# A change to a kernel

A Trainium2 kernel in Tile for eight cores. Each change is traced through the code before it is run; then its result is given, and at the end why.

## The inputs

From the reference program:

~~~python
D_MODEL = 1024
BATCH = 1
SEQ = 256
DEPTH = 1
MEM_LEN = 256
D_RNN = D_MODEL
LRU_HEADS = 16
LRU_HEAD_DIM = D_RNN // LRU_HEADS
LRU_CONV = 4
LRU_C = 8.0
D_CONV = D_MODEL
CONF_KERNEL = 31
N_BRANCH = 2
D_IN = 2 * D_RNN + 2 * D_CONV + N_BRANCH * D_MODEL
XA_HEADS = 4
XA_HEAD_DIM = D_MODEL // XA_HEADS
N_EXPERTS = 32
TOP_K = 4
D_EXPERT = D_MODEL
SWIGLU_ALPHA = 1.702
SWIGLU_LIMIT = 7.0
MOE_BLOCK = 256
NORM_EPS = 1e-5
kernel_name = "hybrid_rglru_conformer_xattn_moe_encoder"
~~~

The reference program's inputs, by name, type and shape, before any split over the cores:

~~~text
x: bfloat16 [1, 256, 1024]
mem: bfloat16 [1, 256, 1024]
norm_mix_g: bfloat16 [1, 1024]
w_in: bfloat16 [1, 1024, 6144]
b_branch_gate: bfloat16 [1, 2, 1024]
lru_conv_w: bfloat16 [1, 4, 1024]
lru_conv_b: bfloat16 [1, 1024]
lru_w_a: bfloat16 [1, 2, 16, 64, 64]
lru_b_a: bfloat16 [1, 2, 1024]
lru_w_i: bfloat16 [1, 2, 16, 64, 64]
lru_b_i: bfloat16 [1, 2, 1024]
lru_lambda: bfloat16 [1, 2, 1024]
w_rnn_out: bfloat16 [1, 1024, 1024]
conf_dw_w: bfloat16 [1, 31, 1024]
conf_dw_b: bfloat16 [1, 1024]
conf_ln_g: bfloat16 [1, 1024]
conf_ln_b: bfloat16 [1, 1024]
w_conf_out: bfloat16 [1, 1024, 1024]
w_out: bfloat16 [1, 1024, 1024]
norm_xa_g: bfloat16 [1, 1024]
norm_mem_g: bfloat16 [1, 1024]
xa_w_q: bfloat16 [1, 1024, 1024]
xa_w_kv: bfloat16 [1, 1024, 2048]
xa_w_o: bfloat16 [1, 1024, 1024]
norm_ffn_g: bfloat16 [1, 1024]
router_w: bfloat16 [1, 1024, 32]
router_b: bfloat16 [1, 32]
exp_w_up: bfloat16 [1, 32, 1024, 2048]
exp_b_up: bfloat16 [1, 32, 2048]
exp_w_down: bfloat16 [1, 32, 1024, 1024]
exp_b_down: bfloat16 [1, 32, 1024]
final_norm_g: bfloat16 [1024]
~~~

## The kernel

This version passes the check below.

~~~python
import concourse.bass as bass
from concourse import mybir
BF = mybir.dt.bfloat16
F32 = mybir.dt.float32
I32 = mybir.dt.int32
AF = mybir.ActivationFunctionType
ALU = mybir.AluOpType
AX = mybir.AxisListType
ALL = ("core_a", "core_b", "hbm")
RG = [list(range(8))]
EPS = 1e-5
DEBUG = ""
NRING = 6
SLOT = 4096
NTMP = 10
CAP = 64
def input_shard_spec():
    col = (None, None, ALL)
    return {
        "b_branch_gate": col,
        "lru_conv_w": col,
        "lru_conv_b": (None, ALL),
        "lru_w_a": (None, None, ALL, None, None),
        "lru_b_a": col,
        "lru_w_i": (None, None, ALL, None, None),
        "lru_b_i": col,
        "lru_lambda": col,
        "w_rnn_out": col,
        "conf_dw_w": col,
        "conf_dw_b": (None, ALL),
        "conf_ln_g": (None, ALL),
        "conf_ln_b": (None, ALL),
        "w_conf_out": col,
        "w_out": col,
        "norm_xa_g": (None, ALL),
        "xa_w_q": (None, None, ("core_a", "core_b")),
        "xa_w_o": col,
        "norm_ffn_g": (None, ALL),
        "router_w": (None, ALL, None),
        "exp_w_up": (None, ALL, None, None),
        "exp_b_up": (None, ALL, None),
        "exp_w_down": (None, ALL, None, None),
        "exp_b_down": (None, ALL, None),
        "final_norm_g": (ALL,),
    }
def kernel(tc, ins, outs):
    nc = tc.nc
    V, S, G, T = nc.vector, nc.scalar, nc.gpsimd, nc.tensor
    out = outs[0]
    def dep(a, b):
        tc.add_manual_dep(
            a.ins, b.ins.name,
            mybir.DependencyInfo(mybir.DependencyClass.Sync, mybir.DependencyReason.DATA),
            reason="bounded load queue")
    with tc.sbuf_pool(name="cst", bufs=1) as cp, tc.sbuf_pool(name="tmp", bufs=NTMP) as tp, tc.sbuf_pool(name="big", bufs=1) as bp:
        names = [0]
        def sb(shape, dt=F32, pool=cp):
            names[0] += 1
            return pool.tile(shape, dt, name=f"t{names[0]}")
        def tmp(shape, dt=F32):
            return tp.tile(shape, dt, name="tmp")
        def at(off, shape, dt=BF):
            names[0] += 1
            return bp.tile(shape, dt, name=f"b{names[0]}", offset=int(off))
        BX = 0
        M1 = [24832 + i * SLOT for i in range(9)]
        M2 = [24832 + (9 + i) * SLOT for i in range(7)]
        M3 = [24832 + (16 + i) * SLOT for i in range(4)]
        RS = [24832 + (20 + i) * SLOT for i in range(NRING)]
        M4 = [24832 + (20 + NRING + i) * SLOT for i in range(3)]
        st_sb, stg = sb([128, 4]), sb([128, 8, 4])
        yr, yrg = sb([128, 512], BF), at(M3[0], [128, 8, 512])
        sl, slg = [sb([128, 256], BF) for _ in range(2)], [at(M3[2 + a], [128, 8, 256]) for a in range(2)]
        x2p, x2g = [sb([128, 97]) for _ in range(2)], [sb([128, 8, 97]) for _ in range(2)]
        rec = [sb([128, 8, 128], BF) for _ in range(2)]
        x3p, x3g = [sb([128, 65]) for _ in range(2)], [sb([128, 8, 65]) for _ in range(2)]
        mgo, oo = ([sb([128, 256], BF) for _ in range(2)] for _ in range(2))
        x1p = at(BX + 20512, [128, 4, 2, 129], F32)
        ident = sb([128, 128], BF)
        G.memset(ident[:], 0.0)
        G.affine_select(out=ident[:], in_=ident[:], compare_op=ALU.not_equal, fill=1.0, base=0,
                        pattern=[[-1, 128]], channel_multiplier=1)
        mhalf = sb([128, 4])
        V.memset(mhalf[:], -0.5)
        pid = nc.sync.partition_id()
        xt = at(M1[3], [128, 2, 1024])
        nc.sync.dma_start(out=xt[:], in_=ins["x"][0].rearrange("(a p) f -> p a f", p=128))
        R0, R1, R2 = sb([8, 128], BF), sb([50, 128], BF), sb([7, 128], BF)
        row = {}
        n = 0
        for nm, ap, cnt, eng in (
            ("gmix", ins["norm_mix_g"][0].rearrange("(k p) -> k p", p=128), 8, R0),
            ("dw", ins["conf_dw_w"][0], 31, R1),
            ("cw", ins["lru_conv_w"][0], 4, R1), ("cb", ins["lru_conv_b"][:, :], 1, R1),
            ("lam", ins["lru_lambda"][0], 2, R1), ("ba", ins["lru_b_a"][0], 2, R1), ("bi", ins["lru_b_i"][0], 2, R1),
            ("gmem", ins["norm_mem_g"][0].rearrange("(k p) -> k p", p=128), 8, R1),
            ("db", ins["conf_dw_b"][:, :], 1, 0), ("lg", ins["conf_ln_g"][:, :], 1, 0),
            ("lb", ins["conf_ln_b"][:, :], 1, 0), ("bg", ins["b_branch_gate"][0], 2, 0),
            ("gxa", ins["norm_xa_g"][:, :], 1, 0), ("gff", ins["norm_ffn_g"][:, :], 1, 0),
        ):
            n = {"dw": 8, "db": 60}.get(nm, n)
            row[nm] = (n, cnt, ap)
            if eng:
                n0 = n - (0 if eng is R0 else 8)
                (G if nm in ("lam", "ba", "bi", "gmem") else S).dma_start(out=eng[n0:n0 + cnt, :], in_=ap)
            if nm == "cb":
                S.activation(sb([128, 1])[:], mhalf[:, 0:1], AF.Tanh)
            n += cnt
        def small(*nms):
            for nm in nms:
                n, c, ap = row[nm]
                nc.sync.dma_start(out=R2[n - 60:n - 60 + c, :], in_=ap)
        wbd = at(M1[6] + 8960, [128, 4, 128])
        G.memset(wbd[:], 0.0)
        def gatew(gi, nm):
            for h in range(2):
                nc.sync.dma_start(
                    out=wbd[h * 64:(h + 1) * 64, gi:gi + 2, h * 64:(h + 1) * 64],
                    in_=ins[nm][0, :, h].rearrange("z i j -> i z j"))
        wi = at(M1[0], [128, 6, 8, 128])
        wv_in = ins["w_in"][0].rearrange("(k p) (s f) -> p s k f", p=128, s=6)
        def load_wi(s):
            nc.sync.dma_start(out=wi[:, s], in_=wv_in[:, s, :, bass.ds(pid * 128, 128)])
        load_wi(3)
        load_wi(2)
        gatew(0, "lru_w_a")
        load_wi(0)
        gatew(2, "lru_w_i")
        memt = at(M2[0], [128, 2, 1024])
        nc.sync.dma_start(out=memt[:], in_=ins["mem"][0].rearrange("(a p) f -> p a f", p=128))
        load_wi(1)
        small("db", "lg")
        load_wi(4)
        small("lb", "bg")
        load_wi(5)
        small("gxa", "gff")
        def colw(nm, off, rows="(p k) f -> p k f"):
            t = at(off, [128, 8, 128])
            nc.sync.dma_start(out=t[:], in_=ins[nm][0].rearrange(rows, p=128))
            return t
        rw, rbr, fgr, bup, bdn = sb([128, 32], BF), sb([1, 32], BF), sb([1, 128], BF), sb([64, 128], BF), sb([4, 1024], BF)
        wrnn = colw("w_rnn_out", M2[3])
        nc.sync.dma_start(out=rw[:], in_=ins["router_w"][0])
        kvv = ins["xa_w_kv"][0].rearrange("(k p) f -> p k f", p=128)
        wk, wv, wq = at(M2[5], [128, 8, 256]), at(M4[0], [128, 8, 256]), at(M2[6], [128, 8, 256])
        nc.sync.dma_start(out=wk[:], in_=kvv[:, :, bass.ds((pid // 2) * 256, 256)])
        nc.sync.dma_start(out=rbr[:], in_=ins["router_b"][:, :])
        nc.sync.dma_start(out=wv[:], in_=kvv[:, :, bass.ds((pid // 2) * 256 + 1024, 256)])
        nc.sync.dma_start(out=fgr[:], in_=ins["final_norm_g"][:].rearrange("(o f) -> o f", o=1))
        wcf = colw("w_conf_out", M2[3] + 2048)
        nc.sync.dma_start(out=bup[:], in_=ins["exp_b_up"][0].rearrange("e (f p) -> (e f) p", p=128))
        wout = colw("w_out", M2[4])
        nc.sync.dma_start(out=bdn[:], in_=ins["exp_b_down"][0])
        nc.sync.dma_start(out=wq[:], in_=ins["xa_w_q"][0].rearrange("(k p) f -> p k f", p=128))
        wo = colw("xa_w_o", M2[4] + 2048, "(k p) f -> p k f")
        order = RS + [M1[6], M1[7], M1[8]] + M1[0:6] + [M2[0]] + M3 + [M2[3], M2[5], M2[6], M2[1], M2[2]] + M4 + [M2[4]]
        sched = [("u", 0), ("u", 1), ("d", 0), ("u", 2), ("d", 1), ("u", 3), ("d", 2), ("d", 3)]
        bank = {"u": [[] for _ in range(4)], "d": [[] for _ in range(4)]}
        srcs = []
        for kind, e in sched:
            for k in range(8 if kind == "u" else 4):
                if kind == "u":
                    src = ins["exp_w_up"][0, e, k * 128:(k + 1) * 128, :]
                    srcs.append((kind, e, [src[:, 0:1024], src[:, 1024:2048]]))
                else:
                    src = ins["exp_w_down"][0, e, k * 256:(k + 1) * 256, :]
                    srcs.append((kind, e, [src[0:128, :], src[128:256, :]]))
        done, freed = [0], [0]
        def halves_to(n_, ins_=None):
            while done[0] < min(n_, 2 * len(srcs)):
                i, h = divmod(done[0], 2)
                kind, e, src = srcs[i]
                if h == 0:
                    bank[kind][e].append(at(order[i % len(order)], [128, 2, 1024]))
                d = nc.sync.dma_start(out=bank[kind][e][-1][:, h], in_=src[h])
                if ins_ is not None:
                    dep(d, ins_)
                done[0] += 1
        def burst(n_, ins_=None):
            halves_to(min(done[0] + n_, 2 * len(order)), ins_)
        def used():
            freed[0] += 1
            halves_to(2 * (freed[0] + len(order)))
        burst(11)
        identf = sb([128, 128])
        V.tensor_copy(identf[:], ident[:])
        tri = sb([128, 128], BF)
        G.memset(tri[:], 1.0)
        G.affine_select(out=tri[:], in_=tri[:], compare_op=ALU.is_ge, fill=0.0, base=0,
                        pattern=[[1, 128]], channel_multiplier=-1)
        io_i = sb([128, CAP], I32)
        G.iota(io_i[:], pattern=[[1, CAP]], base=1, channel_multiplier=0)
        onesb = sb([128, 128], BF)
        V.memset(onesb[:], 1.0)
        onesf = sb([128, 128])
        V.memset(onesf[:], 1.0)
        iot = sb([128, CAP], BF)
        V.tensor_copy(iot[:], io_i[:])
        vpad = sb([128, 2, 286], BF)
        V.memset(vpad[:], 0.0)
        xpad = sb([128, 2, 259], BF)
        V.memset(xpad[:], 0.0)
        mg, og = ([at(M + a * SLOT, [128, 8, 256]) for a in range(2)] for M in (BX, BX + 8192))
        x1g = at(BX + 16384, [128, 8, 129], F32)
        cc_cm = tc.collective(replica_groups=RG, sems=15,
                              shared_outs=[t[:] for t in (stg, yrg, *slg, *mg, x1g, *og, *x2g, *rec, *x3g)])
        cc = cc_cm.__enter__()
        sem = list(cc.sems)
        H = [slice(a * 128, (a + 1) * 128) for a in range(2)]
        def split(dst, src):
            S.copy(dst[:, 0], src)
            return V.tensor_tensor(dst[:, 1], src, dst[:, 0], op=ALU.subtract)
        DEAL = "R (j k) f -> S (R j) k f"
        def gather(dst, src, pattern="R p f -> S p R f"):
            s = sem.pop()
            dst = dst[:]
            inc = cc.remote_dma_broadcast_einops(dst, src[:], remote_sem=s, repeat=pattern, sizes={"k": 8} if pattern is DEAL else None)
            cc.wait_inc(s, inc, acquire=[dst])
        def pow_m05(dst, src, n_):
            G.tensor_tensor(dst, src, mhalf[:, 0:n_], op=ALU.pow)
        def rstd_of(ss, n_=2):
            t = sb([128, n_])
            r = sb([128, n_])
            V.tensor_scalar(t[:], ss, 1.0 / 1024, EPS, op0=ALU.mult, op1=ALU.add)
            pow_m05(r[:], t[:], n_)
            return r
        fin_dbg = []
        psU_cm = tc.psum_pool(name="psU", bufs=1)
        pu2 = psU_cm.__enter__()
        psA_cm = tc.psum_pool(name="psA", bufs=6)
        pp = psA_cm.__enter__()
        def ps(shape, dt=F32):
            return pp.tile(shape, dt, name="ps")
        def mm(o, l, r, i, n_):
            T.matmul(o, l, r, start=(i == 0), stop=(i == n_ - 1))
        wrm = sb([128, 512], BF)
        V.memset(wrm[:], 0.0)
        pw = ps([128, 512])
        vec = sb([128, 96])
        def rows(R, n, lo):
            p = ps([128, n], BF)
            T.transpose(p[:], R[:], ident[0:n, 0:n])
            V.tensor_copy(vec[:, lo:lo + n], p[:])
        def vc(nm, i=0, w=1):
            return vec[:, row[nm][0] + i:row[nm][0] + i + w]
        hvec = sb([128, 96])
        def hv(nm, i=0, w=1):
            return hvec[:, row[nm][0] + i:row[nm][0] + i + w]
        vecb, hident, dg = sb([128, 64], BF), sb([128, 128], BF), at(M1[6], [128, 35, 128])
        sp, ch, nch = sb([128, 2]), sb([128, 2]), sb([128, 2])
        bro, rwf = sb([128, 160]), sb([128, 32])
        rb, fg = bro[:, 0:32], bro[:, 32:160]
        def prep_vectors():
            V.tensor_scalar(hident[:], ident[:], 0.5, None, op0=ALU.mult)
            V.tensor_copy(vecb[:, 0:58], vec[:, 0:58])
            V.tensor_scalar(hvec[:, 0:58], vec[:, 0:58], 0.5, None, op0=ALU.mult)
            d0 = row["dw"][0] + 16
            G.tensor_tensor(dg[:, 16:31], hident[:].unsqueeze(1).to_broadcast([128, 15, 128]),
                            vecb[:, d0:d0 + 15].unsqueeze(2).to_broadcast([128, 15, 128]), op=ALU.mult)
        def taps(js):
            for j in js:
                V.tensor_scalar(dg[:, j], hident[:], vc("dw", j), None, op0=ALU.mult)
        def taps4():
            V.tensor_tensor(dg[:, 31:35], identf[:].unsqueeze(1).to_broadcast([128, 4, 128]),
                            vc("cw", 0, 4).unsqueeze(2).to_broadcast([128, 4, 128]), op=ALU.mult)
        def prep_lambda():
            u0, u1, u2, u3 = sb([128, 2]), sb([128, 2]), sb([128, 2]), sb([128, 2])
            V.tensor_scalar(u0[:], vc("lam", 0, 2), -1.0, None, op0=ALU.mult)
            V.tensor_tensor(u0[:], u0[:], vc("lam", 0, 2), op=ALU.max)
            S.activation(u1[:], u0[:], AF.Exp, scale=-1.0)
            yield
            V.tensor_scalar(u2[:], u1[:], 1.0, None, op0=ALU.add)
            S.activation(u3[:], u2[:], AF.Ln)
            yield
            V.tensor_scalar(u0[:], u2[:], -1.0, None, op0=ALU.add)
            V.tensor_tensor(u0[:], u1[:], u0[:], op=ALU.subtract)
            V.reciprocal(u2[:], u2[:])
            V.tensor_tensor(u0[:], u0[:], u2[:], op=ALU.mult)
            V.tensor_tensor(u3[:], u3[:], u0[:], op=ALU.add)
            V.tensor_scalar(u0[:], vc("lam", 0, 2), -1.0, 0.0, op0=ALU.mult, op1=ALU.max)
            V.tensor_tensor(sp[:], u0[:], u3[:], op=ALU.add)
            V.tensor_scalar(ch[:], sp[:], -4.0, None, op0=ALU.mult)
            V.tensor_scalar(nch[:], sp[:], 4.0, None, op0=ALU.mult)
            yield
        def prep_rows():
            pb = ps([128, 160])
            T.matmul(pb[:, 0:32], onesb[0:1, :], rbr[:], start=True, stop=True)
            T.matmul(pb[:, 32:160], onesb[0:1, :], fgr[:], start=True, stop=True)
            V.tensor_copy(bro[:], pb[:])
            V.tensor_copy(rwf[:], rw[:])
        def norm_stats(src):
            ss = sb([128, 2])
            junk, jv = tmp([128, 1024], BF), tmp([128, 1024], BF)
            V.tensor_tensor_reduce(out=jv[:], in0=src[:, 1], in1=src[:, 1], scale=1.0, scalar=0.0, op0=ALU.mult, op1=ALU.add, accum_out=ss[:, 1:2])
            S.activation(junk[:], src[:, 0], AF.Square, accum_out=ss[:, 0:1])
            return ss
        def norm_T(src, bs):
            pq = {b: ps([128, 2, 256], BF) for b in bs}
            for b in bs:
                for i in range(2):
                    for a in range(2):
                        k = 2 * b + i
                        T.transpose(pq[b][:, i, a * 128:(a + 1) * 128], src[:, a, k * 128:(k + 1) * 128], ident[:])
            return pq
        def norm_split(pq, gname, o):
            for b in pq:
                for i in range(2):
                    S.activation(o[:, 2 * b + i, 0], pq[b][:, i], AF.Copy, scale=vc(gname, 2 * b + i))
                for i in range(2):
                    kk = 2 * b + i
                    V.scalar_tensor_tensor(o[:, kk, 1], pq[b][:, i], vc(gname, kk), o[:, kk, 0], op0=ALU.mult, op1=ALU.subtract)
        def bcast_rows(cols):
            w = cols.shape[1]
            p = ps([128, w * 128])
            for j in range(w):
                T.matmul(p[:, j * 128:(j + 1) * 128], cols[:, j:j + 1].to_broadcast([128, 128]), identf[:], start=True, stop=True)
            return p
        ET = mybir.EngineType
        order_cm = tc.manual_schedule(engines={ET.PE, ET.DVE, ET.Activation, ET.Pool})
        order_cm.__enter__()
        pidv = nc.vector.partition_id()
        ssx = norm_stats(xt)
        hT = at(M1[4], [128, 8, 2, 256])
        def warm(n):
            p = pu2.tile([128, 512], F32, name="pu")
            for _ in range(n):
                T.matmul(p[:], wrm[:, 0:128], wrm[:], start=True, stop=True)
        warm(4)
        ph = norm_T(xt, range(4))
        rows(R0, 8, 0)
        warm(4)
        xo = sb([128, 2, 128], BF)
        V.tensor_copy(xo[:], xt[:, :, bass.ds(pidv * 128, 128)])
        pxo = ps([128, 256], BF)
        for a in range(2):
            T.transpose(pxo[:, H[a]], xo[:, a], ident[:])
        xT = sb([128, 256])
        S.copy(xT[:], pxo[:])
        rows(R1, 50, 8)
        rx = rstd_of(ssx[:])
        prep_vectors()
        norm_split(ph, "gmix", hT)
        lam_steps = prep_lambda()
        next(lam_steps)
        rbc = sb([128, 256])
        def zacc(p, s, lo=0, hi=16):
            for i in range(lo, hi):
                mm(p[:], wi[:, s, i // 2], hT[:, i // 2, i % 2], i, 16)
        def zout(p):
            o = tmp([128, 256])
            V.tensor_tensor(o[:], p[:], rbc[:], op=ALU.mult)
            return o
        pzg = ps([128, 256])
        zacc(pzg, 3)
        prb = bcast_rows(rx)
        next(lam_steps)
        S.copy(rbc[:], prb[:])
        taps(range(0, 6))
        zg = zout(pzg)
        pzv = ps([128, 256])
        zacc(pzv, 2)
        thg = tmp([128, 256])
        S.activation(thg[:], zg[:], AF.Tanh, scale=0.5)
        taps(range(6, 14))
        zv = zout(pzv)
        vf = tmp([128, 256])
        V.scalar_tensor_tensor(vf[:], thg[:], 1.0, zv[:], op0=ALU.add, op1=ALU.mult)
        pzr = ps([128, 256])
        zacc(pzr, 0)
        split(vpad[:, :, 15:271], vf[:])
        taps(range(14, 16))
        taps4()
        next(lam_steps)
        zr = zout(pzr)
        split(xpad[:, :, 2:258], zr[:])
        pc, pxc = ps([128, 256]), ps([128, 256])
        xc, xcs = sb([128, 256]), sb([128, 2, 256], BF)
        def conv(lo, hi):
            for j in range(lo, hi):
                mm(pc[:], dg[:, j // 2], vpad[:, j % 2, j // 2:j // 2 + 256], j, 62)
        mT = at(M2[1], [128, 8, 2, 256])
        norm_split(norm_T(memt, (0, 1)), "gmem", mT)
        conv(0, 16)
        for i in range(8):
            mm(pxc[:], dg[:, 31 + i // 2], xpad[:, i % 2, i // 2:i // 2 + 256], i, 8)
        V.tensor_scalar(xc[:], pxc[:], vc("cb"), None, op0=ALU.add)
        split(xcs, xc[:])
        conv(16, 26)
        pr, pi = ps([128, 2, 256]), ps([128, 2, 256])
        for pz, w0 in ((pr, 0), (pi, 2)):
            for z in range(2):
                for q in range(2):
                    mm(pz[:, z], wbd[:, w0 + z], xcs[:, q], q, 2)
        rows(R2, 7, 60)
        V.tensor_scalar(hvec[:, 60:67], vec[:, 60:67], 0.5, None, op0=ALU.mult)
        conv(26, 62)
        ssm = sb([128, 2])
        mjunk = tmp([128, 1024], BF)
        V.tensor_tensor_reduce(out=mjunk[:], in0=memt[:, 0], in1=memt[:, 0], scale=1.0, scalar=0.0, op0=ALU.mult, op1=ALU.add, accum_out=ssm[:, 0:1])
        thr, thi = tmp([128, 2, 256]), tmp([128, 2, 256])
        av, qv = tmp([128, 2, 256]), tmp([128, 2, 256])
        for z in range(2):
            S.activation(thr[:, z], pr[:, z], AF.Tanh, scale=0.5, bias=hv("ba", z))
        for z in range(2):
            S.activation(av[:, z], thr[:, z], AF.Exp, scale=ch[:, z:z + 1], bias=ch[:, z:z + 1])
        for z in range(2):
            S.activation(qv[:, z], thr[:, z], AF.Tanh, scale=nch[:, z:z + 1], bias=nch[:, z:z + 1])
        for z in range(2):
            S.activation(thi[:, z], pi[:, z], AF.Tanh, scale=0.5, bias=hv("bi", z))
        a2, uu = tmp([128, 2, 256]), tmp([128, 2, 256])
        V.tensor_tensor(a2[:], av[:], av[:], op=ALU.mult)
        V.scalar_tensor_tensor(a2[:], a2[:], 1.0, qv[:], op0=ALU.add, op1=ALU.mult)
        S.activation(a2[:], a2[:], AF.Sqrt)
        for z in range(2):
            V.scalar_tensor_tensor(uu[:, z], thi[:, z], 1.0, xc[:], op0=ALU.add, op1=ALU.mult)
        V.scalar_tensor_tensor(uu[:], uu[:], 0.5, a2[:], op0=ALU.mult, op1=ALU.mult)
        hf, hb = tmp([128, 256]), tmp([128, 258])
        c2 = at(M4[1] + 2048, [128, 2, 256], F32)
        V.tensor_scalar(c2[:, 0], pc[:], vc("db"), None, op0=ALU.add)
        S.activation(c2[:, 1], c2[:, 0], AF.Square)
        S.activation(sb([128, 1])[:], mhalf[:, 0:1], AF.Tanh)
        V.tensor_tensor_scan(hf[:], av[:, 0], uu[:, 0], 0.0, op0=ALU.mult, op1=ALU.add)
        pmem = norm_T(memt, (2, 3))
        pst = ps([128, 4])
        for a in range(2):
            for q in range(2):
                T.matmul(pst[:, 2 * q + a:2 * q + a + 1], c2[:, q, a * 128:(a + 1) * 128], onesf[:, 0:1], start=True, stop=True)
        sent = V.tensor_copy(st_sb[:], pst[:])
        gather(stg, st_sb)
        burst(8, sent)
        pzgr = ps([128, 256])
        zacc(pzgr, 1)
        V.tensor_tensor_scan(hb[:, 256:0:-1], av[:, 1, ::-1], uu[:, 1, ::-1], 0.0, op0=ALU.mult, op1=ALU.add)
        G.tensor_tensor(hf[:], hf[:], hb[:, 1:257], op=ALU.add)
        norm_split(pmem, "gmem", mT)
        S.activation(mjunk[:], memt[:, 1], AF.Square, accum_out=ssm[:, 1:2])
        zgr = zout(pzgr)
        mr = rstd_of(ssm[:])
        tg0, tg1 = (at(M4[2] + 2048 + i * 1024, [128, 256], F32) for i in range(2))
        pz0, pz1 = ps([128, 256]), ps([128, 256])
        zacc(pz0, 4)
        tot = sb([128, 4])
        mv, ab, mq = sb([128, 4]), sb([128, 4]), sb([128, 2])
        sg, tg, ge = tmp([128, 256]), tmp([128, 256]), tmp([128, 256])
        S.activation(sg[:], zgr[:], AF.Square)
        V.tensor_reduce(tot[:], stg[:].rearrange("p r s -> p s r"), axis=AX.X, op=ALU.add)
        V.tensor_scalar(mv[:], tot[:], 1.0 / 1024, None, op0=ALU.mult)
        V.tensor_scalar(sg[:], sg[:], 0.044715, 1.0, op0=ALU.mult, op1=ALU.add)
        V.tensor_tensor(mq[:], mv[:, 0:2], mv[:, 0:2], op=ALU.mult)
        V.tensor_tensor(sg[:], sg[:], zgr[:], op=ALU.mult)
        V.tensor_tensor(mq[:], mv[:, 2:4], mq[:], op=ALU.subtract)
        V.tensor_scalar(mq[:], mq[:], 0.0, EPS, op0=ALU.max, op1=ALU.add)
        pow_m05(ab[:, 0:2], mq[:], 2)
        S.activation(tg[:], sg[:], AF.Tanh, scale=0.7978845608028654)
        V.scalar_tensor_tensor(ge[:], tg[:], 1.0, zgr[:], op0=ALU.add, op1=ALU.mult)
        V.scalar_tensor_tensor(ab[:, 2:4], mv[:, 0:2], -1.0, ab[:, 0:2], op0=ALU.mult, op1=ALU.mult)
        V.scalar_tensor_tensor(hf[:], ge[:], 0.5, hf[:], op0=ALU.mult, op1=ALU.mult)
        sent = split(yr[:].rearrange("p (h t) -> p h t", h=2), hf[:])
        gather(yrg, yr, DEAL)
        KT, Vm, mbs = at(M4[1], [128, 2, 256], F32), at(M4[2], [128, 2, 256], F32), sb([128, 256])
        def keys(p, dt, lo, hi):
            for k in range(lo, hi):
                mm(p[:], wk[:, k // 2, dt * 128:(dt + 1) * 128], mT[:, k // 2, k % 2], k, 16)
        def values(mt):
            p = ps([128, 256])
            for k in range(16):
                mm(p[:], mT[:, k // 2, k % 2, mt * 128:(mt + 1) * 128], wv[:, k // 2], k, 16)
            return p
        def vout(mt, p):
            S.mul(Vm[:, mt], p[:], mr[:, mt:mt + 1])
        mbc = bcast_rows(mr)
        S.copy(mbs[:], mbc[:])
        pk = [ps([128, 256])]
        keys(pk[0], 0, 0, 8)
        pab = bcast_rows(ab)
        keys(pk[0], 0, 8, 16)
        zacc(pz1, 5)
        cn, thn = tmp([128, 256]), tmp([128, 256])
        V.tensor_tensor(cn[:], c2[:, 0], pab[:, 0:256], op=ALU.mult)
        V.tensor_tensor(cn[:], cn[:], pab[:, 256:512], op=ALU.add)
        S.activation(thn[:], cn[:], AF.Tanh, scale=hv("lg"), bias=hv("lb"))
        V.tensor_scalar(cn[:], cn[:], hv("lg"), hv("lb"), op0=ALU.mult, op1=ALU.add)
        for a in range(2):
            V.scalar_tensor_tensor(cn[:, H[a]], thn[:, H[a]], 1.0, cn[:, H[a]], op0=ALU.add, op1=ALU.mult)
            sent = split(sl[a][:].rearrange("p (h t) -> p h t", h=2), cn[:, H[a]])
            gather(slg[a], sl[a], DEAL)
        burst(3, sent)
        z0 = zout(pz0)
        S.activation(tg0[:], z0[:], AF.Tanh, scale=0.5, bias=hv("bg", 0))
        z1 = zout(pz1)
        S.activation(tg1[:], z1[:], AF.Tanh, scale=0.5, bias=hv("bg", 1))
        V.tensor_tensor(KT[:, 0], pk[0][:], mbs[:], op=ALU.mult)
        def mm2(o, w, x, a=None):
            for k in range(16):
                c = (k % 2) * 256 if a is None else (k % 2) * 128
                mm(o[:], w[:, k // 2], x[:, k // 2, c:c + (256 if a is None else 128)], k, 16)
        pya = ps([128, 256])
        mm2(pya, wrnn, yrg)
        V.scalar_tensor_tensor(tg0[:], tg0[:], 1.0, pya[:], op0=ALU.add, op1=ALU.mult)
        def merge(a):
            p = ps([128, 128])
            mm2(p, wcf, slg[a], a)
            V.scalar_tensor_tensor(tg1[:, H[a]], tg1[:, H[a]], 1.0, p[:], op0=ALU.add, op1=ALU.mult)
            V.tensor_tensor(tg0[:, H[a]], tg0[:, H[a]], tg1[:, H[a]], op=ALU.add)
            sent = split(mgo[a][:].rearrange("p (h t) -> p h t", h=2), tg0[:, H[a]])
            gather(mg[a], mgo[a], DEAL)
            return sent
        merge(0)
        sent = merge(1)
        burst(6, sent)
        pk.append(ps([128, 256]))
        keys(pk[1], 1, 0, 16)
        V.tensor_tensor(KT[:, 1], pk[1][:], mbs[:], op=ALU.mult)
        x1T, x1s, sq1 = sb([128, 256]), tmp([128, 256]), tmp([128, 256])
        for a in range(2):
            p = ps([128, 128])
            mm2(p, wout, mg[a], a)
            V.scalar_tensor_tensor(x1T[:, H[a]], p[:], 0.5, xT[:, H[a]], op0=ALU.mult, op1=ALU.add)
            S.activation(sq1[:, H[a]], x1T[:, H[a]], AF.Square)
            V.tensor_scalar(x1s[:, H[a]], x1T[:, H[a]], vc("gxa"), None, op0=ALU.mult)
            hi, lo = (x1p[:, :, a, h * 64:h * 64 + 64].bitcast(BF) for h in range(2))
            xs = x1s[:, H[a]].unsqueeze(1).to_broadcast([128, 4, 128])
            S.copy(hi, xs)
            V.tensor_tensor(lo, xs, hi, op=ALU.subtract)
            pss = ps([128, 1])
            T.matmul(pss[:], sq1[:, H[a]], onesf[:, 0:1], start=True, stop=True)
            sent = V.tensor_copy(x1p[:, :, a, 128], pss[:].to_broadcast([128, 4]))
        s_ = sem.pop()
        inc = cc.remote_dma_broadcast_einops(x1g[:], x1p[:].rearrange("p j a c -> p (j a) c"), remote_sem=s_, rearrange="R p S c -> S p R c")
        cc.wait_inc(s_, inc, acquire=[x1g[:]])
        burst(12, sent)
        vout(0, values(0))
        q_t, PT, Pf = sb([128, 2, 128]), sb([128, 2, 128]), tmp([128, 256])
        prep_rows()
        mx, nb, sm, ri, t1, sc1 = (sb([128, 1]) for _ in range(6))
        dri = sb([128, 128])
        V.tensor_reduce(t1[:], x1g[:, :, 128:129].rearrange("p r s -> p s r"), axis=AX.X, op=ALU.add)
        rs1 = rstd_of(t1[:], 1)
        V.tensor_scalar(sc1[:], rs1[:], 1.0 / 16, None, op0=ALU.mult)
        pq = [ps([128, 128]) for _ in range(2)]
        for dt in range(2):
            for k in range(16):
                mm(pq[dt][:], wq[:, k // 2, dt * 128:(dt + 1) * 128],
                   x1g[:, k // 2, (k % 2) * 64:(k % 2) * 64 + 64].bitcast(BF), k, 16)
            (S.copy if dt else V.tensor_copy)(q_t[:, dt], pq[dt][:])
        psc = ps([128, 256])
        for dt in range(2):
            mm(psc[:], q_t[:, dt], KT[:, dt], dt, 2)
        pv1 = values(1)
        V.tensor_reduce(mx[:], psc[:], axis=AX.X, op=ALU.max)
        V.scalar_tensor_tensor(nb[:], mx[:], -1.0, sc1[:], op0=ALU.mult, op1=ALU.mult)
        S.activation(Pf[:], psc[:], AF.Exp, scale=sc1[:], bias=nb[:], accum_out=sm[:])
        vout(1, pv1)
        V.reciprocal(ri[:], sm[:])
        V.tensor_scalar(dri[:], identf[:], ri[:], None, op0=ALU.mult)
        ppt = [ps([128, 128]) for _ in range(2)]
        for mt in range(2):
            T.matmul(ppt[mt][:], Pf[:, mt * 128:(mt + 1) * 128], dri[:], start=True, stop=True)
            (S.copy if mt else V.tensor_copy)(PT[:, mt], ppt[mt][:])
        for dt in range(2):
            po = ps([128, 128])
            for mt in range(2):
                mm(po[:], Vm[:, mt, dt * 128:(dt + 1) * 128], PT[:, mt], mt, 2)
            sent = split(oo[dt][:].rearrange("p (h t) -> p h t", h=2), po[:])
            gather(og[dt], oo[dt])
        burst(5, sent)
        warm(7)
        pw_ = [ps([128, 128]) for _ in range(2)]
        for dt in range(2):
            for a in range(2):
                for j in range(8):
                    mm(pw_[a][:], wo[:, j // 2 * 2 + dt], og[dt][:, j // 2 * 2 + a, (j % 2) * 128:(j % 2) * 128 + 128], dt * 8 + j, 16)
        x2T, xgf, xgb, sq2 = sb([128, 256]), tmp([128, 256]), sb([128, 256], BF), tmp([128, 256])
        for a in range(2):
            V.tensor_tensor(x2T[:, H[a]], pw_[a][:], x1T[:, H[a]], op=ALU.add)
            V.tensor_scalar(xgf[:, H[a]], x2T[:, H[a]], vc("gff"), None, op0=ALU.mult)
            S.activation(sq2[:, H[a]], x2T[:, H[a]], AF.Square)
            S.activation(xgb[:, H[a]], x2T[:, H[a]], AF.Copy, scale=vc("gff"))
            pxl, ptx = ps([128, 33]), ps([128, 128], BF)
            T.matmul(pxl[:, 0:32], xgf[:, H[a]], rwf[:], start=True, stop=True)
            T.matmul(pxl[:, 32:33], sq2[:, H[a]], onesf[:, 0:1], start=True, stop=True)
            T.transpose(ptx[:], xgb[:, H[a]], ident[:])
            V.tensor_copy(x2p[a][:, 64:97], pxl[:])
            sent = V.tensor_copy(x2p[a][:, 0:64].bitcast(BF), ptx[:])
            gather(x2g[a], x2p[a])
        burst(2 * len(order), sent)
        pxt = ps([128, 2, 128])
        for a in range(2):
            T.transpose(pxt[:, a], x2T[:, H[a]], identf[:])
        x2tok = sb([128, 2, 128])
        S.copy(x2tok[:], pxt[:])
        lgt, m8, msk, ex = sb([128, 2, 32]), sb([128, 2, 8]), sb([128, 2, 32]), sb([128, 2, 32])
        nm, es, ei, rs2 = sb([128, 2]), sb([128, 2]), sb([128, 2]), [None] * 2
        gate, mo, gatef = sb([128, 2, 4], BF), sb([128, 2, 4], BF), sb([128, 2, 4])
        posm = sb([128, 2, 4])
        Sel, SelW = at(BX + 16384, [128, 2, 4, CAP]), at(BX + 17408, [128, 2, 4, CAP])
        hg = at(BX, [128, 8, 4 * CAP])
        pgat = [ps([128, 2, 4 * CAP]) for _ in range(4)]
        def route(a):
            s2, t2 = sb([128, 1]), sb([128, 32])
            V.tensor_reduce(s2[:], x2g[a][:, :, 96:97].rearrange("p r s -> p s r"), axis=AX.X, op=ALU.add)
            rs2[a] = rstd_of(s2[:], 1)
            V.tensor_reduce(t2[:], x2g[a][:, :, 64:96].rearrange("p r s -> p s r"), axis=AX.X, op=ALU.add)
            V.scalar_tensor_tensor(lgt[:, a], t2[:], rs2[a][:], rb, op0=ALU.mult, op1=ALU.add)
            V.max(m8[:, a], lgt[:, a])
            V.tensor_scalar(msk[:, a], lgt[:, a], m8[:, a, 3:4], None, op0=ALU.is_ge)
            V.tensor_copy(mo[:, a], msk[:, a, bass.ds(pidv * 4, 4)])
            ppos = ps([128, 4])
            if a:
                T.matmul(ppos[:], onesb[:], mo[:, 0], start=True, stop=False)
            T.matmul(ppos[:], tri[:], mo[:, a], start=(a == 0), stop=True)
            return ppos
        def select(a, es):
            for e in es:
                (G if a and e == 0 else V).tensor_scalar(Sel[:, a, e], iot[:], posm[:, a, e:e + 1], rs2[a][:], op0=ALU.is_equal, op1=ALU.mult)
        def pick(a):
            for k in range(8):
                T.matmul(pgat[k // 2][:, k % 2], x2g[a][:, k, 0:64].bitcast(BF), Sel[:, a].rearrange("p e c -> p (e c)"),
                         start=(a == 0 and k % 2 == 0), stop=(a == 1 and k % 2 == 1))
                if a and k % 2:
                    (V.tensor_copy if k % 4 == 1 else S.copy)(hg[:, k - 1:k + 1], pgat[k // 2][:])
        warm(7)
        pos0 = route(0)
        warm(3)
        V.tensor_tensor(posm[:, 0], pos0[:], mo[:, 0], op=ALU.mult)
        select(0, range(4))
        pick(0)
        warm(4)
        pos1 = route(1)
        warm(2)
        V.tensor_tensor(posm[:, 1], pos1[:], mo[:, 1], op=ALU.mult)
        select(1, range(4))
        pick(1)
        for a in range(2):
            V.tensor_scalar(nm[:, a:a + 1], m8[:, a, 0:1], -1.0, None, op0=ALU.mult)
            S.activation(ex[:, a], lgt[:, a], AF.Exp, bias=nm[:, a:a + 1])
        V.tensor_tensor(ex[:], ex[:], msk[:], op=ALU.mult)
        V.tensor_reduce(es[:], ex[:], axis=AX.X, op=ALU.add)
        V.reciprocal(ei[:], es[:])
        for a in range(2):
            V.tensor_scalar(gatef[:, a], ex[:, a, bass.ds(pidv * 4, 4)], ei[:, a:a + 1], None, op0=ALU.mult)
        V.tensor_copy(gate[:], gatef[:])
        for a in range(2):
            for e in range(4):
                V.tensor_scalar(SelW[:, a, e], iot[:], posm[:, a, e:e + 1], gatef[:, a, e:e + 1], op0=ALU.is_equal, op1=ALU.mult)
        order_cm.__exit__(None, None, None)
        pcnt, cmax, cmi, csum = ps([1, 8]), sb([1, 1]), sb([1, 1], I32), sb([1, 4])
        T.matmul(pcnt[:], onesb[:, 0:1], mo[:].rearrange("p a e -> p (a e)"), start=True, stop=True)
        V.tensor_copy(csum[:], pcnt[:, 0:4])
        V.tensor_tensor(csum[:], csum[:], pcnt[:, 4:8], op=ALU.add)
        V.tensor_reduce(cmax[:], csum[:], axis=AX.X, op=ALU.max)
        V.tensor_copy(cmi[:], cmax[:])
        gT, SWT = sb([4, 256], BF), at(BX + 18432, [128, 2, 256])
        def gate_T():
            pgt, psw = ps([4, 256], BF), ps([128, 2, 256], BF)
            for a in range(2):
                T.transpose(pgt[:, H[a]], gate[:, a], ident[:])
                for q in range(2):
                    T.transpose(psw[:, q, H[a]], SelW[:, a, 2 * q:2 * q + 2].rearrange("p e c -> p (e c)"), ident[:])
            V.tensor_copy(gT[:], pgt[:])
            S.copy(SWT[:], psw[:])
        acts = [None] * 4
        def up(e):
            pg = pu2.tile([128, 8, CAP], F32, name="pg")
            pu = pu2.tile([128, 8, CAP], F32, name="pu")
            def reg(f):
                return (pg if f < 8 else pu)[:, f % 8]
            for p, f in ((pg, 0), (pu, 8)):
                T.matmul(p[:], bup[:], ident[0:64, e * 16 + f:e * 16 + f + 8].unsqueeze(2).to_broadcast([64, 8, CAP]), start=True, stop=False)
            for k in range(8):
                w = wts[k][:].rearrange("p a b -> p (a b)")
                for f in range(16):
                    T.matmul(reg(f), w[:, f * 128:(f + 1) * 128], hg[:, k, e * CAP:(e + 1) * CAP], start=False, stop=(k == 7 and f % 8 == 7))
                used()
            g1, th, u1, t1_ = (tmp([128, 8, CAP]) for _ in range(4))
            if e < 3:
                act = acts[e] = tmp([128, 8, CAP], BF)[:]
            else:
                acts[e] = at(BX + 20480, [128, 8, 2 * CAP])
                act = acts[e][:, :, CAP:2 * CAP]
                G.memset(acts[e][:, :, 0:CAP], 0.0)
            V.tensor_scalar(g1[:], pg[:], 7.0, None, op0=ALU.min)
            S.activation(th[:], g1[:], AF.Tanh, scale=0.851)
            V.tensor_scalar(u1[:], pu[:], 7.0, -7.0, op0=ALU.min, op1=ALU.max)
            V.scalar_tensor_tensor(t1_[:], th[:], 1.0, g1[:], op0=ALU.add, op1=ALU.mult)
            V.scalar_tensor_tensor(act, u1[:], 1.0, t1_[:], op0=ALU.add, op1=ALU.mult)
        ysb = at(BX + 4096, [128, 8, 2, CAP])
        def down(e):
            py = pb2.tile([128, 8, CAP], F32, name="py")
            for f in range(8):
                w = wts[f // 2][:, f % 2]
                for c in range(8):
                    T.matmul(py[:, c], w[:, c * 128:(c + 1) * 128], acts[e][:, f], start=(f == 0 and c == 0), stop=(f == 7 and c == 7))
                if f % 2:
                    used()
            V.tensor_scalar(ysb[:, :, e % 2], py[:], 0.5, None, op0=ALU.mult)
        def add(y, w, last=False):
            for h in range(2):
                for a in range(2):
                    T.matmul(acc[a][h][:], w[:, H[a]], y[:, h * 512:(h + 1) * 512], start=False, stop=last)
        def combine():
            pt = pb2.tile([128, 8, 128], BF, name="pt")
            for c in range(8):
                T.transpose(pt[:, c], ysb[:, c].rearrange("p e s -> p (e s)"), ident[:])
            y = at(BX + 8192, [128, 1024])
            S.copy(y[:], pt[:].rearrange("p c s -> p (c s)"))
            return y
        y23 = at(BX + 10240, [128, 1024])
        def rows_2():
            pt = pb2.tile([64, 8, 128], BF, name="pt")
            for c in range(8):
                T.transpose(pt[:, c], ysb[:, c, 0], ident[:])
            S.copy(y23[0:64, :], pt[:].rearrange("p c s -> p (c s)"))
        def down_3():
            pl = [pu2.tile([128, 512], F32, name=nm) for nm in ("pg", "pu")]
            for f in range(8):
                w = wts[f // 2][:, f % 2]
                for h in range(2):
                    T.matmul(pl[h][:], acts[3][:, f], w[:, h * 512:(h + 1) * 512], start=(f == 0), stop=(f == 7))
                if f % 2:
                    used()
            S.mul(y23[64:128, 0:512], pl[0][64:128, :], 0.5)
            V.tensor_scalar(y23[64:128, 512:1024], pl[1][64:128, :], 0.5, None, op0=ALU.mult)
            add(y23, SWT[:, 1], True)
        def overflow():
            most = nc.values_load(cmi[0:1, 0:1], min_val=0, max_val=256, skip_runtime_bounds_check_because="a count of 256 tokens")
            sel, selw, swt = (at(BX + i * 512, [p, 256]) for i, p in ((0, 128), (1, 128), (2, CAP)))
            hx, actx, aT = at(BX + 1536, [128, 8, CAP]), at(BX + 2560, [CAP, 1024]), at(BX + 12288, [128, 8, CAP])
            yx = at(BX + 8192, [CAP, 1024])
            brow = at(BX + 13312, [1, 2048])
            def bank4(shape, dt=F32):
                return [pool.tile(shape, dt, name=nm) for pool, nm in ((pu2, "pg"), (pu2, "pu"), (pb2, "py"), (pb2, "pt"))]
            with tc.If(most > CAP, preferred_fallthrough_block=False):
                with tc.For_i(0, 3, 1):
                    V.tensor_scalar(posm[:], posm[:], -float(CAP), None, op0=ALU.add)
                    with tc.For_i(0, 4, 1) as e:
                        w = [at(order[i], [128, 2, 1024]) for i in range(12)]
                        for k in range(8):
                            nc.sync.dma_start(out=w[k][:].rearrange("p a b -> p (a b)"),
                                              in_=ins["exp_w_up"][0, bass.ds(e, 1), k * 128:(k + 1) * 128, :].rearrange("o p f -> p (o f)"))
                        for k in range(4):
                            nc.sync.dma_start(out=w[8 + k][:],
                                              in_=ins["exp_w_down"][0, bass.ds(e, 1), k * 256:(k + 1) * 256, :].rearrange("o (a p) f -> p (o a) f", p=128))
                        nc.sync.dma_start(out=brow[:], in_=ins["exp_b_up"][0, bass.ds(e, 1), :])
                        pick_, _, _, pT = bank4([128, 512])
                        pT = pT[:].bitcast(BF)
                        for a in range(2):
                            c = slice(a * CAP, (a + 1) * CAP)
                            V.tensor_scalar(sel[:, c], iot[:], posm[:, a, bass.ds(e, 1)], rs2[a][:], op0=ALU.is_equal, op1=ALU.mult)
                            V.tensor_scalar(selw[:, c], iot[:], posm[:, a, bass.ds(e, 1)], gatef[:, a, bass.ds(e, 1)], op0=ALU.is_equal, op1=ALU.mult)
                            T.transpose(pT[0:CAP, H[a]], selw[:, c], ident[:])
                            for k in range(8):
                                T.matmul(pick_[:, k * CAP:(k + 1) * CAP], x2g[a][:, k, 0:64].bitcast(BF), sel[:, c],
                                         start=(a == 0 and k == 0), stop=(a == 1 and k == 7))
                        V.tensor_copy(hx[:], pick_[:].rearrange("p (k c) -> p k c", k=8))
                        V.tensor_copy(swt[:], pT[0:CAP, 0:256])
                        pz = bank4([CAP, 512])
                        for q in range(4):
                            T.matmul(pz[q][:], onesb[0:1, 0:CAP], brow[:, q * 512:(q + 1) * 512], start=True, stop=False)
                        for k in range(8):
                            for q in range(4):
                                T.matmul(pz[q][:], hx[:, k], w[k][:].rearrange("p a b -> p (a b)")[:, q * 512:(q + 1) * 512], start=False, stop=(k == 7))
                        for h in range(2):
                            g1, th, u1, t1_ = (tmp([CAP, 512]) for _ in range(4))
                            V.tensor_scalar(g1[:], pz[h][:], 7.0, None, op0=ALU.min)
                            S.activation(th[:], g1[:], AF.Tanh, scale=0.851)
                            V.tensor_scalar(u1[:], pz[2 + h][:], 7.0, -7.0, op0=ALU.min, op1=ALU.max)
                            V.scalar_tensor_tensor(t1_[:], th[:], 1.0, g1[:], op0=ALU.add, op1=ALU.mult)
                            V.scalar_tensor_tensor(actx[:, h * 512:(h + 1) * 512], u1[:], 1.0, t1_[:], op0=ALU.add, op1=ALU.mult)
                        pa, p0, p1, _ = bank4([128, 512])
                        pa = pa[:].bitcast(BF)
                        for f in range(8):
                            T.transpose(pa[:, f * CAP:(f + 1) * CAP], actx[:, f * 128:(f + 1) * 128], ident[0:CAP, 0:CAP])
                        V.tensor_copy(aT[:], pa[:, 0:8 * CAP].rearrange("p (f c) -> p f c", f=8))
                        for f in range(8):
                            for h, p in enumerate((p0, p1)):
                                T.matmul(p[0:CAP, :], aT[:, f], w[8 + f // 2][:, f % 2, h * 512:(h + 1) * 512], start=(f == 0), stop=(f == 7))
                        for h, p in enumerate((p0, p1)):
                            V.tensor_scalar(yx[:, h * 512:(h + 1) * 512], p[0:CAP, :], 0.5, None, op0=ALU.mult)
                        add(yx, swt)
        for kind, e in sched:
            wts = bank[kind][e]
            if kind == "u":
                up(e)
                if e == 0:
                    gate_T()
                    psA_cm.__exit__(None, None, None)
                    psB_cm = tc.psum_pool(name="psB", bufs=1, reuse_waits="tile")
                    pb2 = psB_cm.__enter__()
                    acc = [[pb2.tile([128, 512], F32, name=f"acc{a}{h}") for h in range(2)] for a in range(2)]
            elif e < 3:
                down(e)
                if e == 0:
                    for a in range(2):
                        for h in range(2):
                            T.matmul(acc[a][h][:], gT[:, H[a]], bdn[:, h * 512:(h + 1) * 512], start=True, stop=False)
                if e == 1:
                    y01 = combine()
                if e == 2:
                    rows_2()
                    add(y01, SWT[:, 0])
            else:
                overflow()
                order_cm = tc.manual_schedule(engines={ET.PE, ET.DVE, ET.Activation, ET.Pool})
                order_cm.__enter__()
                epst, dum = sb([128, 1]), sb([128, 1])
                V.memset(epst[:], EPS)
                S.activation(dum[:], posm[:, 0, 0:1], AF.Copy)
                S.activation(dum[:], epst[:], AF.Sqrt)
                down_3()
        part = [at(BX + 4096 + a * 2048, [128, 1024]) for a in range(2)]
        ot = [at(BX + a * 2048, [128, 1024]) for a in range(2)]
        x3, ss3, jk, t3 = sb([128, 2, 128]), sb([128, 2]), sb([128, 128]), sb([128, 2])
        for a in range(2):
            S.copy(part[a][:, 0:512], acc[a][0][:])
            V.tensor_copy(part[a][:, 512:1024], acc[a][1][:])
            sm_ = sem.pop()
            inc = cc.remote_dma_broadcast_einops(rec[a][:], part[a][:], remote_sem=sm_, rearrange="R p (S c) -> S p R c")
            cc.wait_inc(sm_, inc, acquire=[rec[a][:]])
        pwm = pb2.tile([128, 512], F32, name="py")
        for _ in range(8):
            T.matmul(pwm[:], wrm[:, 0:128], wrm[:], start=True, stop=True)
        for a in range(2):
            pf = pu2.tile([128, 128], F32, name="pg" if a else "pu")
            for r in range(8):
                mm(pf[:], ident[:], rec[a][:, r], r, 8)
            V.tensor_tensor(x3[:, a], pf[:], x2tok[:, a], op=ALU.add)
            S.activation(jk[:], x3[:, a], AF.Square, accum_out=x3p[a][:, 64:65])
            V.tensor_tensor(x3p[a][:, 0:64].bitcast(BF), x3[:, a], fg, op=ALU.mult)
            gather(x3g[a], x3p[a])
        for a in range(2):
            V.tensor_reduce(t3[:, a:a + 1], x3g[a][:, :, 64:65].rearrange("p r s -> p s r"), axis=AX.X, op=ALU.add)
            S.activation(t3[:, a:a + 1], t3[:, a:a + 1], AF.Sqrt, scale=1.0 / 1024, bias=epst[:])
        for a in range(2):
            V.reciprocal(t3[:, a:a + 1], t3[:, a:a + 1])
            o, i_ = ot[a][:].rearrange("p (r c) -> p r c", r=8), x3g[a][:, :, 0:64].bitcast(BF)
            V.tensor_scalar(o, i_, t3[:, a:a + 1], None, op0=ALU.mult)
        for a in range(2):
            (S if a else nc.sync).dma_start(out=out[0, a * 128:(a + 1) * 128, :], in_=ot[a][:])
        order_cm.__exit__(None, None, None)
        psB_cm.__exit__(None, None, None)
        psU_cm.__exit__(None, None, None)
        cc_cm.__exit__(None, None, None)
~~~

## The check

Each version is built for the chip and then run in the instruction-level simulator with its race detector on. The run must end, and the outputs must be finite and agree with the reference within bounds. A version can fail by a data race, a semaphore race, a deadlock, NaN or inf, wrong values, a read of memory that it has not written, or a refusal by the build. The simulator fills memory that was never written with NaN and refuses most reads of bytes that still belong to an earlier tile. Tile gives a tile its slot at its first write; tiles of one tag take their slots in the order in which the code first writes them, while other ready work may be reordered; a deadlock over slots is found when the kernel is built.

## Change 1, to the kernel above

~~~diff
--- before.py
+++ after.py
@@ -181,7 +181,7 @@
         def used():
             freed[0] += 1
             halves_to(2 * (freed[0] + len(order)))
-        burst(11)
+        burst(14)
         identf = sb([128, 128])
         V.tensor_copy(identf[:], ident[:])
         tri = sb([128, 128], BF)
@@ -695,8 +695,8 @@
                     used()
             V.tensor_scalar(ysb[:, :, e % 2], py[:], 0.5, None, op0=ALU.mult)
         def add(y, w, last=False):
-            for h in range(2):
-                for a in range(2):
+            for a in range(2):
+                for h in range(2):
                     T.matmul(acc[a][h][:], w[:, H[a]], y[:, h * 512:(h + 1) * 512], start=False, stop=last)
         def combine():
             pt = pb2.tile([128, 8, 128], BF, name="pt")
@@ -831,10 +831,8 @@
         for a in range(2):
             V.tensor_reduce(t3[:, a:a + 1], x3g[a][:, :, 64:65].rearrange("p r s -> p s r"), axis=AX.X, op=ALU.add)
             S.activation(t3[:, a:a + 1], t3[:, a:a + 1], AF.Sqrt, scale=1.0 / 1024, bias=epst[:])
-        for a in range(2):
             V.reciprocal(t3[:, a:a + 1], t3[:, a:a + 1])
-            o, i_ = ot[a][:].rearrange("p (r c) -> p r c", r=8), x3g[a][:, :, 0:64].bitcast(BF)
-            V.tensor_scalar(o, i_, t3[:, a:a + 1], None, op0=ALU.mult)
+            V.tensor_scalar(ot[a][:].rearrange("p (r c) -> p r c", r=8), x3g[a][:, :, 0:64].bitcast(BF), t3[:, a:a + 1], None, op0=ALU.mult)
         for a in range(2):
             (S if a else nc.sync).dma_start(out=out[0, a * 128:(a + 1) * 128, :], in_=ot[a][:])
         order_cm.__exit__(None, None, None)
~~~

### Trace

1. Hunks in order.
 - `burst(11)` → `burst(14)`: three more unconditional load halves on `nc.sync`, issued before the vectors are prepared. It touches `done`, `order[5]` and `order[6]`, and shifts every later burst up to `burst(5)` by three halves.
 - `add`: the loops over `h` and `a` swap. It touches the four `acc` banks, `w` and `y`.
 - Tail: the two `a` loops merge, so reciprocal and scaling for a=0 precede the reduce for a=1. It touches `t3`, `x3g`, `ot`.

2. Halves of the first burst. `halves_to(min(done[0] + n_, 2 * len(order)))` runs with `done[0]`=0, and `i, h = divmod(done[0], 2)`.
 - Before: halves 0..10, so i=0..4 whole and i=5 h=0. `RS` has NRING=6 entries, so every tile lay in `RS`.
 - After: half 11 is i=5 h=1 (`RS[5]`); halves 12 and 13 are i=6, h=0 and 1.
 - `order = RS + [M1[6], M1[7], M1[8]] + ...`, so `order[6]` = `M1[6]` = 24832 + 24576 = 49408. The tile `[128, 2, 1024]` in bf16 is 4096 bytes: 49408..53503.

3. Who else lives at 49408? `dg = at(M1[6], [128, 35, 128])`: 35·128·2 = 8960 bytes, 49408..58367. This covers the whole new tile. `wbd` starts at `M1[6] + 8960` = 58368 and does not meet it.

4. Which of the two gets the bytes first? The new tile's first write is the sync DMA of half 12. At `burst(14)`, `ins_` is None, so no `dep` holds it; its source is DRAM. `dg` is first written later, by `G.tensor_tensor(dg[:, 16:31], ...)` in `prep_vectors()`, called after `rows(R1, 50, 8)`. That write needs the `R1` loads, a transpose and vector copies. The weight tile is therefore first both in code order and in readiness. Before the change, half 12 belonged to `burst(8, sent)`, with `sent` the copy of `pst`, and `pst` comes from `c2`, which comes from the finished `pc`: `dg` had already been written and its last read issued.

5. When does the weight tile release its bytes? The first entry of `sched` is `("u", 0)` with eight tiles, i=0..7, so i=6 is `wts[6]` of `up(0)`. Its readers are the 16 matmuls at k=6, `T.matmul(reg(f), w[...], hg[:, k, ...])`. The tile is released only after those.

6. Can those matmuls run without `dg`? Follow `hg` back: `hg` is copied from `pgat`, which `pick` fills from `x2g`; `x2g` is gathered from `x2p`, which needs `x2T`, hence `x1T`, hence `mg`. `mg` gathers `tg0`, which includes `yrg` and `slg` products. `slg` comes from `cn`, which comes from `c2[:, 0]`, which is `pc` plus bias. `pc` is written by `mm(pc[:], dg[:, j // 2], ...)`, and `pxc` also reads `dg[:, 31 + i // 2]`. So `up(0)` cannot begin until `dg` has been written.

7. The cycle: `dg`'s first write waits for release of the tile at `M1[6]`; that release waits for `up(0)` at k=6; those wait for `hg`; `hg` waits for `conv`, and `conv` for `dg`. Could the scheduler put `dg` first? Half 12 would have to be passed over while ready, and the sync queue in front of it holds only loads of inputs into areas free at the start. In addition, `manual_schedule` pins PE, DVE, Activation and Pool to code order, so Pool would stop at the `dg` write. Nothing printed orders `dg` ahead of the DMA. The cycle stands.

8. Later bursts, shifted by three: `burst(8)` ends at 22, `burst(3)` at 25, `burst(6)` at 31, `burst(12)` at 43, `burst(5)` at 48. At 43 the last is i=21, `M2[5]` (`wk`), whose last reader `keys(pk[1], 1, 0, 16)` is already issued. At 48 the last is i=23, `M2[1]` (`mT`), last read by `values(1)` before that burst. `M1[0]`, `M1[1]` at `burst(8)` precede the last `zacc` in code, but `wi` already owns those bytes and its readers need no later load. These close.

9. `add`: four separate full-bank accumulators `[128, 512]` fp32, each receiving one matmul per call with the same `start` and `stop`. The sum per bank is unchanged, and TensorE matmuls complete in issue order. Closed.

10. Tail: for a=0, reduce, sqrt on ScalarE, reciprocal and scale; then a=1. VectorE waits on ScalarE for a=0, and ScalarE's a=1 sqrt waits only on VectorE's later reduce. There is no cycle, and `t3` columns are written before they are read. `ot[a]` keeps its offset, 2048 bytes each. Closed.

11. Ranking: only the first hunk gives a fault, and no race or NaN can precede it, since a deadlock over slots is found when the kernel is built. The forecast is a deadlock over the bytes at `M1[6]`, found when the kernel is built.

Verdict before the run: it deadlocks (chance of passing: 4 in 100).

### Result

The version deadlocked.

~~~text
concourse.bass_interp.DeadlockException: Deadlock detected!
Tile pg_1461 (needed by I-1463, InstMatmult from kernel.py::669) is waiting for a slot of tag 'pg' (without tag= or offset=, a tile's tag is its name) of pool 'psU' (bufs=1); all of that tag's slots are held by pg_1277.
Tile b71_254 (needed by I-320, InstTensorTensor from kernel.py::258) is waiting for a slot of tag 'offset=49408 bytes=8960 bufs=1 align_bytes=32' of pool 'big' (bufs=1); live tiles on the bytes of that tag's free slots: b52_213.
Tile b171_1297 (needed by I-1298, InstDMACopy from kernel.py::175) is waiting for a slot of tag 'offset=106752 bytes=4096 bufs=1 align_bytes=32' of pool 'big' (bufs=1); all of that tag's slots are held by b46_195.
Tile b172_1316 (needed by I-1317, InstDMACopy from kernel.py::175) is waiting for a slot of tag 'offset=110848 bytes=4096 bufs=1 align_bytes=32' of pool 'big' (bufs=1); all of that tag's slots are held by b47_198.
Tile b173_1335 (needed by I-1336, InstDMACopy from kernel.py::175) is waiting for a slot of tag 'offset=114944 bytes=4096 bufs=1 align_bytes=32' of pool 'big' (bufs=1); all of that tag's slots are held by b48_201.
Tile b174_1354 (needed by I-1355, InstDMACopy from kernel.py::175) is waiting for a slot of tag 'offset=119040 bytes=4096 bufs=1 align_bytes=32' of pool 'big' (bufs=1); all of that tag's slots are held by b49_204.
Tile b175_1373 (needed by I-1374, InstDMACopy from kernel.py::175) is waiting for a slot of tag 'offset=123136 bytes=4096 bufs=1 align_bytes=32' of pool 'big' (bufs=1); all of that tag's slots are held by b50_207.
Tile b176_1392 (needed by I-1393, InstDMACopy from kernel.py::175) is waiting for a slot of tag 'offset=127232 bytes=4096 bufs=1 align_bytes=32' of pool 'big' (bufs=1); all of that tag's slots are held by b51_210.
If the tiles on a line above must be live at the same time, raise bufs= for their tag or give some of them another tag.
[cut]
~~~

## Trying a fix

Steps 2 to 7 found it: `b71_254`, 8960 bytes at 49408, is `dg`, kept out by `b52_213`, the weight tile of halves 12 and 13. A repair can start `M1[6]` only after `dg`; twelve halves exactly fill `RS`, the only ring without earlier owners. The message is cut.

~~~diff
--- before.py
+++ after.py
@@ -182,5 +182,5 @@
             freed[0] += 1
             halves_to(2 * (freed[0] + len(order)))
-        burst(14)
+        burst(12)
         identf = sb([128, 128])
         V.tensor_copy(identf[:], ident[:])
~~~

Half 11 only completes `RS[5]`, so `M1[6]` again waits for the burst behind `pst`. Later totals become 20, 23, 29, 41 and 46. The tiles they newly start are at `M1[2]`, `M1[5]` and `M2[3]`, whose earlier readers all stand before those bursts in the code. No space is added, and the `add` and tail hunks keep their data order. The remaining risk is a hidden ordering fault in the tail or a shifted load. Chance of passing: 93 in 100.

The patched version passed the check.

The run confirms that a first burst ending at half 11, inside `RS`, removes the deadlock, and that the shifted totals pass (not run on a chip). The patch cures the fault and adds no order beyond the passing kernel's. It gives up two of the three extra early halves. The `order` list is another place to mend: its seventh entry could be `M1[3]`, where `xt` needs no later load.

## Why change 1 failed

The rule, from the text of the check, is that a tile takes its slot at its first write; bytes placed by offset then stay with it until its last use. Of tiles placed by offset that overlap, Tile keeps the first writes in program order, and with `burst(14)` half 12 stands before the first write of `dg`. In the passing kernel `burst(11)` stopped at half 10, inside `RS`, and half 12 came with `burst(8, sent)`, whose `sent` follows the last `conv`. That order protected `dg`.

On a chip. The build stops while the instructions are being ordered, so no program exists and nothing reaches a chip.

The trace in hindsight. Steps 2 to 7 decided it: half 12 as i=6, the address 49408, the missing `dep`, and the path from `dg` through `conv` to `hg`. Recounted, step 8's totals 22, 25, 31, 43 and 48 hold as arithmetic, as do i=21 for `M2[5]` and i=23 for `M2[1]`; the patched version ends its first six bursts at 12, 20, 23, 29, 41 and 46.

One sentence goes too far: step 6 says that `up(0)` cannot begin until `dg` has been written. Its bias matmuls read only `bup` and `ident`; the matmuls that read `hg` must wait, which is all the cycle needs.

Step 7's remark on `manual_schedule` rests on a builder call whose code is left out; the cycle stands without it. The closures of the `add` swap and the tail merge, in steps 9 and 10, agree with the simulator run, since the patched version keeps both edits, though no run tested either alone.

To carry over. When an early, unconditional prefetch is lengthened, compute which `order` entry its last half reaches. Check whether a fixed-offset tile first written later overlaps those bytes while the prefetched tile's readers depend on it.
